# A change to a kernel

A Trainium2 kernel in raw Bass. Each change is traced through the code before it is run; then its result is given, and at the end why.

## The inputs

From the reference program:

~~~python
D_MODEL = 1024
BATCH = 1
SEQ = 512
DEPTH = 1
HEAD_DIM = 128
N_HEADS = D_MODEL // HEAD_DIM
GDN_HEADS = N_HEADS // 2
NSA_HEADS = N_HEADS - GDN_HEADS
GDN_WIDTH = GDN_HEADS * HEAD_DIM
NSA_WIDTH = NSA_HEADS * HEAD_DIM
GDN_CONV = 4
GDN_CHUNK = 64
CMP_BLOCK = 32
CMP_STRIDE = 16
SEL_BLOCK = 64
N_SELECT = 16
WINDOW = 512
Q_BLOCK = 128
D_FF = 2816
FFN_CONV = 3
N_GATES = 3
IN_SPLITS = (GDN_WIDTH, GDN_WIDTH, GDN_WIDTH, GDN_WIDTH, GDN_HEADS, GDN_HEADS,
             NSA_WIDTH, HEAD_DIM, HEAD_DIM, HEAD_DIM, HEAD_DIM, HEAD_DIM, HEAD_DIM,
             N_GATES * NSA_HEADS)
N_IN = 4 * GDN_WIDTH + 2 * GDN_HEADS + NSA_WIDTH + 6 * HEAD_DIM + N_GATES * NSA_HEADS
EPS = 1e-6
NEG_INF = -1e30
FORCE_BONUS = 1e4
CHUNK = 64
N_META = 16
META_PAD = (CHUNK - N_META % CHUNK) % CHUNK
RMS_EPS = 1e-6
GLA_HEADS = 4
GLA_DK = D_MODEL // 8
GLA_DV = D_MODEL // 4
GLA_GATE_RANK = 16
GLA_GATE_NORM = 16.0
GLA_QK = GLA_HEADS * GLA_DK
GLA_VW = GLA_HEADS * GLA_DV
def setup_inputs(seed=0):
    out = dict(first_inputs(seed))
    for name, value in second_inputs(seed + 1).items():
        if name != "x":
            out[name + "_2"] = value
    return out
def setup_inputs(seed=0):
    import zlib
    import numpy as np
    out = dict(_drawn_inputs(seed))
    spreads = {}
    factors = {'norm1_w': 4.274,
     'gdn_out_norm_w': 5.154,
     'nsa_q_norm_w': 8.0,
     'nsa_k_norm_cmp': 29.367,
     'nsa_k_norm_slc': 8.0,
     'nsa_k_norm_win': 8.0,
     'cmp_k_pos': 8.0,
     'cmp_v_pos': 61.259,
     'norm2_w': 3.692,
     'ffn_conv_b': 3.82,
     'gla_b_gate_2': 2.83,
     'gla_norm_w_2': 98.561,
     'ssd_d_2': 200.0,
     'ssd_norm_w_2': 182.304,
     'ln_final_w_2': 22.825,
     'ln_mix_w_2': 3.583,
     'ssd_conv_b_2': 32.753,
     'ln_ffn_w_2': 64.0}
    for name, (base, spread) in spreads.items():
        noise = np.random.default_rng([zlib.crc32(name.encode()), seed]).standard_normal(out[name].shape)
        drawn = base * np.exp(spread * noise) if base else spread * noise
        out[name] = __import__('jax').numpy.asarray(drawn.astype(out[name].dtype))
    for name, factor in factors.items():
        out[name] = (out[name] * factor).astype(out[name].dtype)
    return out
~~~

## The kernel

This version passes the check below. Parts that the changes do not touch are left out, as marked.

~~~python
import concourse.bass as bass
from concourse import mybir
from contextlib import ExitStack
F32 = mybir.dt.float32
R32 = mybir.dt.float32r
U32 = mybir.dt.uint32
ALU = mybir.AluOpType
ACT = mybir.ActivationFunctionType
AX = mybir.AxisListType
M, A_, S_ = ALU.mult, ALU.add, ALU.subtract
NEG = -1e30
EPS = 1e-6
class Mark:
    def __init__(self, name, sem, base):
        self.name, self.sem, self.base = name, sem, base
class Line:
    def __init__(self, e):
        self.e, self.met, self.sent, self.end = e, {}, {}, None
    def wait_ge(self, mark, v):
        v += mark.base
        if v > self.met.get(mark.sem.name, 0):
            self.e.wait_ge(mark.sem, v)
            self.met[mark.sem.name] = v
    def then_inc(self, ins, mark):
        ins.then_inc(mark.sem, 1)
        self.sent[mark.name] = self.sent.get(mark.name, 0) + 1
        self.end = (mark, self.sent[mark.name])
    def settle(self):
        self.wait_ge(*self.end)
CHAINS = [
    [("ada_w", 2), ("w1", 24), ("at_s", 48), ("kV_mm", 3), ("ff", 68), ("qk_mm", 12), ("glo_mm", 2), ("vt_mm", 16),
     ("gk_t", 4), ("up_mm", 8), ("dt_mm", 1), ("x_mm", 48), ("gb_mm", 8), ("usk", 12), ("us", 8), ("w2", 8),
     ("wq_mm", 16), ("sco_mm", 16), ("u_t", 128), ("v_mm", 63), ("vd", 8)],
    [("ada", 22), ("G_mm", 5), ("vm_mm", 4), ("gkd_mm", 4), ("t_mm", 16), ("ijw_mm", 4)],
    [("cmp_h", 4), ("tm_mm", 5), ("g0_mm", 26), ("co_mm", 4), ("gS0_mm", 4), ("dt_c", 2), ("dt_e", 1), ("z_mm", 32),
     ("ab_mm", 112)],
    [("u_mm", 15), ("at_t", 48), ("go_mm", 4), ("gat_mm", 4), ("tM_mm", 4)],
    [("u_all", 15), ("g1_mm", 26), ("wS_mm", 3), ("ga_mm", 16), ("tB_mm", 4)],
    [("me_mm", 1), ("cmp2", 2), ("dc_mm", 2), ("g2_mm", 26), ("go_all", 4), ("gS_mm", 16), ("tBm_mm", 4)],
    [("at_pv", 16), ("go_mm2", 8), ("ss_mm", 32)],
    [("g3_mm", 26), ("gsq_mm", 4), ("cb_mm", 4)],
    [("gall", 4), ("sg_mm", 16)],
    [("scv", 1), ("st_sq", 40)],
    [("hi", 32), ("sco", 16), ("ge_u", 128)],
    [("sc_end", 9), ("wex", 4), ("ph", 64)],
    [("cvs", 12), ("dc_a", 4), ("at_ex", 48), ("c_o", 4), ("fs", 22), ("qk_a", 4), ("vt", 16), ("ga", 16), ("pj_x",
     48), ("gbs", 8), ("mh", 8), ("stg", 112)],
    [("hid", 2), ("me_a", 2), ("g0_sc", 6), ("go_sq", 4), ("fhi", 22), ("gln", 2), ("ge", 8), ("oh", 8), ("dt_x",
     3), ("pj_z", 32)],
    [("me_sq", 1), ("u_sq", 15), ("at_pt", 48), ("go_rt", 4), ("ge_x", 4), ("cv2s", 24)],
    [("u_sr", 5), ("g1_sc", 6), ("go_hi", 4), ("gk_x", 4), ("pj_t", 16)],
    [("w1a", 10), ("g0_ex", 1), ("g2_sc", 6), ("go_c", 8), ("pj_tM", 4)],
    [("at_hi", 16), ("gsq", 8), ("pj_tB", 4)],
    [("g1_ex", 1), ("g3_sc", 6), ("grt", 4), ("pj_tBm", 4)],
    [("g2_ex", 1), ("g3_ex", 1), ("sga", 16)],
    [("ve", 1356), ("fin", 8)],
    [("ada_sum", 22), ("go_rc", 4), ("r1", 8), ("fc", 44), ("qk_v", 8), ("glo", 2), ("G", 5), ("vm", 4), ("gk_m",
     4), ("om", 8), ("up", 8), ("raw0", 2), ("dt_v", 2), ("ctm", 8), ("gm", 8), ("r2", 8), ("pq", 16), ("seld", 8),
     ("gw", 64), ("fr", 8)],
    [("mods", 1), ("nq", 32), ("wdf", 4), ("pl", 64)],
    [("h", 32), ("wsel", 4)],
    [("ve_end", 9), ("ijw", 4)],
    [("w1v", 2), ("blk", 2), ("u_rc", 5), ("at_mx", 48), ("state", 3), ("go_lo", 4), ("fg", 22), ("gcum", 1),
     ("gkn", 4), ("ol", 8), ("cv2", 24), ("ml", 8), ("ab", 112)],
    [("cv", 12), ("tm", 5), ("at_p", 48), ("c_vn", 3), ("flo", 22), ("ge_d", 4), ("dt_av", 1), ("xe", 32)],
    [("u_fin", 15), ("at_lo", 16), ("go_m", 4), ("rd", 16), ("gk_d", 4), ("ss", 32)],
    [("me_v", 2), ("kc", 2), ("me_h", 1), ("g0_dv", 20), ("ge_n", 4), ("pj_cb", 4)],
    [("dc_v", 3), ("g1_dv", 20), ("gk_c", 4), ("xd", 16)],
    [("g0_rd", 1), ("g2_dv", 20), ("gkd", 4), ("yi", 16)],
    [("g1_rd", 1), ("g3_dv", 20), ("gS0", 4), ("yp", 16)],
    [("g2_rd", 1), ("g3_rd", 1), ("gat", 4), ("yv", 16)],
    [("gS", 28), ("mrc", 4)],
    [("grc", 4), ("dgd", 4)],
    [("grs", 4), ("yl", 16)],
]
class Sems:
    def __init__(self, nc, ctx):
        self.made = {}
        for row in CHAINS:
            sem, base = ctx.enter_context(nc.semaphore(row[0][0])), 0
            for name, n in row:
                self.made[name] = Mark(name, sem, base)
                base += n
        self.nc, self.ctx = nc, ctx
    def __call__(self, name):
        if name not in self.made:
            self.made[name] = Mark(name, self.ctx.enter_context(self.nc.semaphore(name)), 0)
        return self.made[name]
def weave(*gens):
    gens = [[g, n, 0.0] for g, n in gens]
    while gens:
        for x in list(gens):
            x[2] += x[1]
            while x[2] >= 1:
                x[2] -= 1
                if next(x[0], 0) == 0:
                    gens.remove(x)
                    break
                yield
def together(*gens):
    for _ in weave(*gens):
        pass
def in_turn(*gens):
    alive = list(gens)
    while alive:
        for x in list(alive):
            if next(x, 0) == 0:
                alive.remove(x)
            yield
def ts(e, out, a, s1, op0, s2=None, op1=None):
    if op1 is None:
        return e.tensor_scalar(out, a, s1, None, op0)
    return e.tensor_scalar(out, a, s1, s2, op0, op1)
def stt(e, out, a, x, b, op0, op1):
    return e.scalar_tensor_tensor(out=out, in0=a, scalar=x, in1=b, op0=op0, op1=op1)
def bc(ap, n):
    a = ap.unsqueeze(2)
    return a.to_broadcast([a.shape[0], a.shape[1], n])
def rep(ap, n):
    a = ap.unsqueeze(1)
    return a.to_broadcast([a.shape[0], n, a.shape[2]])
def flat(ap):
    return ap.rearrange("p a b -> p (a b)")
def quad(ap):
    return ap.rearrange("p (a b) -> p a b", a=4)
CONST = {}
GT = 64
ND = 512 - GT
def const_array():
    import numpy as np
    CONST.clear()
    p = np.arange(128)[:, None]
    i = np.arange(128)[None, :]
    ch = (p // 64) == (i // 64)
    parts = [("ident", p == i), ("ones", np.ones((128, 128))), ("upper", p <= i),
             ("cum64", ch & (p <= i)), ("same64", ch)]
    for l in range(7):
        s = 1 << l
        low, high = (p, i) if l == 0 else (i, p)
# ... lines 140 to 149 left out
    parts.append(("iota", np.broadcast_to(i, (128, 128))))
# ... lines 151 to 214 left out
def _build(nc, D, ctx):
# ... lines 216 to 219 left out
    C = {k: cst[:, o:o + n] for k, (o, n) in CONST.items()}
# ... lines 221 to 239 left out
    ident = C["ident"]
# ... lines 241 to 258 left out
    with ExitStack() as ar:
# ... lines 260 to 280 left out
        with ExitStack() as a2:
# ... lines 282 to 285 left out
            PC = sb("PC", [32, 128], F32, a2)
# ... lines 287 to 375 left out
    with ExitStack() as ar:
        s_ = sb("s_", [128, 16, 128], F32, ar)
        sr = sb("sr", [128, 256], F32, ar)
        top = sb("top", [128, 16, 16], F32, ar)
# ... lines 380 to 383 left out
        paf = sb("paf", [128, 2, 128], F32, ar)
# ... lines 385 to 391 left out
    cand = eq = s_[:, :, :].rearrange("p (h x) k -> p h (x k)", h=8)
    with ExitStack() as ar:
# ... lines 394 to 406 left out
        fin = sb("fin", [128, 8, 512], F32, ar)
# ... lines 408 to 459 left out
    def end_sc(a):
        a.then_inc(a.e.activation(dots[:, 0:1], C["ones"][:, 0:1], ACT.Copy), s("sc_end"))
# ... lines 462 to 466 left out
    def mm(p, out, pairs, start=True, stop=True, check=True):
        for i, (l, r) in enumerate(pairs):
            ins = p.e.matmul(out, l, r, start=start and i == 0, stop=stop and i == len(pairs) - 1,
                             skip_group_check=not check)
        return ins
    def mm3(p, out, pairs, start=True, stop=True, check=True):
        each = []
        for (ah, al), (bh, bl) in pairs:
# ... lines 475 to 515 left out
    def column_sums(p, out, sq, start, stop=True):
        for j in range(4):
            ins = p.e.matmul(out[:, j:j + 1], sq[:, 128 * j:128 * j + 128], C["ones"][:, 0:1], start=start and j == 0,
                             stop=stop, skip_group_check=True)
        return ins
    def on_all_rows(p, out, r):
        for j in range(4):
            ins = p.e.matmul(out[:, 128 * j:128 * j + 128], r[:, j:j + 1].to_broadcast([128, 128]), ident, start=j == 0,
# ... lines 524 to 554 left out
    def norm_table(a):
        a.then_inc(a.e.activation(dots[:, 0:1], C["ones"][:, 0:1], ACT.Sqrt), s("sc"))
# ... lines 557 to 568 left out
    def norm_roots(a, i, src):
# ... lines 570 to 574 left out
        a.then_inc(a.e.activation(dots[:, 0:1], C["ones"][:, 0:1], ACT.Sqrt), s("sc"))
# ... lines 576 to 592 left out
    def norm_ve(v, i, src, wcol, shift=None, out=None):
# ... lines 594 to 603 left out
        for k in range(8):
            if out is not None:
                v.then_inc(stt(v.e, out[:, k, :], src[:, k, :], wcol[:, k:k + 1], bank[6][:, :], M, M), s("fin"))
# ... lines 607 to 632 left out
    def ada_pe(p, i):
        p.wait_ge(s("ada_sum"), ada_at[i])
        for j in range(2):
            c = 2 * i + j
            ins = mm(p, pm[:, c:c + 1], [(mod_acc(i)[:, 128 * j:128 * j + 128], C["ones"][:, 0:1])], check=False)
# ... lines 638 to 696 left out
    def units_pe(p, x):
# ... lines 698 to 700 left out
        for j in range(lo, hi):
# ... lines 702 to 705 left out
            else:
                ins = p.e.matmul(bank[7][0:T, c:c + 1], rs[j % 4][:, 0:T], C["ones"][:, 0:1], start=True, stop=True)
            p.then_inc(ins, s("u_mm"))
    def units_all(p, x):
        lo, hi = UNITS[x]
        p.wait_ge(s("u_sr"), x + 1)
        for j in range(lo, hi):
# ... lines 713 to 717 left out
            else:
                ins = p.e.matmul(bank[4 + j % 3][:, 0:T], ur[0:T, c:c + 1].to_broadcast([T, 128]), ident[0:T, 0:T],
# ... lines 720 to 767 left out
    def blocks_ve(v, c):
# ... lines 769 to 773 left out
        v.then_inc(v.e.tensor_tensor(blk[:, 0:16, :], src[:, :, 0:31], bc(pos[:, 0:16], 31), A_), s("ve"))
        v.then_inc(v.e.tensor_tensor(blk[:, 16:32, :], src[:, :, 1:32], bc(pos[:, 16:32], 31), A_), s("blk"))
# ... lines 776 to 779 left out
    def decay_pe(p):
# ... lines 781 to 783 left out
        p.then_inc(mm(p, bank[3][:, 0:16], [(C["upper"], g16)], check=False), s("dc_mm"))
        p.then_inc(mm(p, bank[3][:, 16:32], [(C["ones"], g16)], check=False), s("dc_mm"))
# ... lines 786 to 803 left out
    def decay_ve(v):
# ... lines 805 to 808 left out
        v.then_inc(v.e.tensor_tensor(u, gA, rep(cc["dtb1"], 4), A_), s("dc_v"))
# ... lines 810 to 813 left out
        v.then_inc(v.e.tensor_tensor(g, u, rep(nA[:, :], 4), M), s("dc_v"))
# ... lines 815 to 825 left out
    def meta_pe(p):
        p.wait_ge(s("me_sq"), 1)
        for k in range(8):
            ins = p.e.matmul(bank[7][:, 64:80], C["ones"], nmt[:, k, :], start=k == 0, stop=k == 7, skip_group_check=True)
# ... lines 830 to 1041 left out
    def lane_pe(p, j):
# ... lines 1043 to 1045 left out
        for i, what in enumerate(LANE):
# ... lines 1047 to 1052 left out
            elif what == "g":
                ins = four(p, ps, lambda h: [(sm["g"][:, j, h:h + 1].to_broadcast([128, 128]), C["upper"])])
            elif what == "beta":
                ins = four(p, ps, lambda h: [(sm["beta"][:, j, h:h + 1].to_broadcast([128, 128]), ident)])
# ... lines 1057 to 1106 left out
    def lane_ve(v, j):
        t, dv = chunk(j), s(f"g{j}_dv")
        ps = quad(bank[j][:, :])
        tt = v.e.tensor_tensor
# ... lines 1111 to 1113 left out
        for i, what in enumerate(LANE):
# ... lines 1115 to 1120 left out
            if what == "beta":
                v.then_inc(tt(AT, ps, Y, M), dv)
                v.then_inc(tt(Y, Y, rep(C["upper"], 4), M), s("ve"))
# ... lines 1124 to 1126 left out
            elif what == "qk":
# ... lines 1128 to 1130 left out
                v.then_inc(tt(XT, AT, rep(C["lvl0"], 4), M), s("ve"))
                v.settle()
                v.then_inc(tt(XT, rep(ident, 4), XT, S_), s(f"g{j}_rd"))
            elif what[0] == "Y":
                v.then_inc(tt(Y, ps, rep(C["lvl" + what[1]], 4), M), dv)
# ... lines 1136 to 1212 left out
        tt = v.e.tensor_tensor
# ... lines 1214 to 1266 left out
    def attn_pe(p):
        for n in range(51):
            if n < 48:
# ... lines 1270 to 1275 left out
                if br == 0:
                    ins = p.e.matmul(ps[:, 0:31], ident, C["cmpadd"][:, 31 * mt:31 * mt + 31], start=False, stop=True,
                                     skip_group_check=True)
                else:
                    ins = p.e.matmul(ps[:, L - 128:L], ident, C["causal"], start=False, stop=True, skip_group_check=True)
# ... lines 1281 to 1293 left out
            if n >= 5 and n % 3 == 2:
# ... lines 1295 to 1302 left out
                pairs = [(vcmp[0:31, :], PC[0:31, 0:128])]
                pairs += [(tm[:, j, 128 * b:128 * b + 128], PT[b][:, 128 * j:128 * j + 128])
                          for b in range(2) for j in range(mt + 1)]
                p.then_inc(mm(p, pm[:, 128:256], pairs, check=False), s("at_pv"))
# ... lines 1307 to 1337 left out
    def attn_ve(v):
# ... lines 1339 to 1343 left out
        for n in range(51):
# ... lines 1345 to 1347 left out
                v.then_inc(v.e.tensor_reduce(s4[:, 0:1], ps[:, 0:span_of(n)], AX.X, ALU.max), s("ve"))
                v.settle()
                v.then_inc(ts(v.e, s4[:, 1:2], s4[:, 0:1], -1e25, ALU.max, -SCL, M), s("at_mx"))
            if 1 <= n < 49:
# ... lines 1352 to 1360 left out
                if br == 0:
                    ins = stt(v.e, P[:, 0:31], P[:, 0:31], s4[:, 3:4], C["cmpmul"][:, 31 * mt:31 * mt + 31], M, M)
# ... lines 1363 to 1592 left out
                v.then_inc(v.e.tensor_copy(km[:, n - 4, :], ps[:, 0:16]), s("ve"))
# ... lines 1594 to 1634 left out
    def logs_ve(v):
# ... lines 1636 to 1643 left out
        for h in range(4):
            v.then_inc(v.e.tensor_tensor_scan(G[:, h, :], C["notfirst"], lt[:, 512 * h:512 * h + 512], 0.0, M, A_),
                       s("ve"))
        for h in range(4):
            ins = v.e.tensor_tensor_scan(Gm[:, h, :], C["ones"][:, 0:16], ltm[:, 16 * h:16 * h + 16], 0.0, M, A_)
# ... lines 1649 to 1665 left out
    def gprep_ve(v, h):
        tt = v.e.tensor_tensor
# ... lines 1668 to 1679 left out
        v.then_inc(v.e.tensor_copy(glg[h % 2][:, :].unsqueeze(2), by8(eG)[:, :, 63:64]), s("ve"))
        v.settle()
        v.then_inc(tt(by8(eN), Gh3[:, :, 63:64].to_broadcast([128, 8, 64]), Gh3, S_), s("ge_d"))
# ... lines 1683 to 1812 left out
    def gscan_ve(v):
# ... lines 1814 to 1820 left out
        for h in range(5):
# ... lines 1822 to 1826 left out
            if here:
                v.wait_ge(s("gkd_mm"), h + 1)
                v.then_inc(ts(v.e, kdt[:, 0, :], bank[2][:, :], C["col01"][:, 0:1], M), s("ve"))
                v.then_inc(ts(v.e, kdt[:, 1, :], bank[2][:, :], C["col01"][:, 1:2], M), s("gkd"))
# ... lines 1831 to 1964 left out
    def project_pe(p, T):
# ... lines 1966 to 1973 left out
        if T == 6:
            p.wait_ge(s("up"), 8)
            p.wait_ge(s("dt_av"), 1)
            p.then_inc(mm(p, bank[3][:, 0:160], [(C["cum64"], flat(av[:, :, :]))], check=False), s("dt_c"))
            p.then_inc(mm(p, bank[3][:, 160:320], [(C["same64"], flat(av[:, :, :]))], start=False, check=False), s("dt_c"))
            p.then_inc(mm(p, bank[5][:, 0:256], [(C["ones"], al2)]), s("dt_e"))
# ... lines 1980 to 2120 left out
    def project_ve(v, T):
        tt = v.e.tensor_tensor
# ... lines 2123 to 2147 left out
        if 20 <= T <= 80 and i == 0:
            v.wait_ge(s("cb_mm"), g)
            v.then_inc(tt(sets[(g - 1) % 2]["cb"][:, :, :], quad(bank[2][:, :]), rep(C["same64"], 4), M), s("pj_cb"))
    def decays_ve(v, T):
        tt = v.e.tensor_tensor
        x = dtx.rearrange("p (a b) -> p a b", a=5)
        a2 = al2.rearrange("p (a b) -> p a b", a=4)
        if T == 1:
# ... lines 2156 to 2159 left out
            v.then_inc(tt(dtt[:, 0:4, :], bank[4][:, 0:128].rearrange("p (a b) -> p a b", a=4), rep(cc["dtb2"], 4), A_),
                       s("ve"))
            v.then_inc(tt(dtt[0:16, 4, :], bank[4][0:16, 128:160], cc["dtb2"][0:16, :], A_), s("dt_v"))
        if T == 4:
# ... lines 2164 to 2167 left out
            v.then_inc(tt(av[:, 0:4, :], dtt[:, 0:4, :], rep(eac[:, 1, :], 4), M), s("ve"))
            v.then_inc(tt(av[0:16, 4, :], dtt[0:16, 4, :], eac[0:16, 1, :], M), s("ve"))
            v.settle()
            v.then_inc(ts(v.e, a2[:, :, 0:32], av[:, 0:4, :], C["col01"][:, 0:1], M), s("ve"))
            v.then_inc(ts(v.e, a2[:, :, 32:64], av[:, 0:4, :], C["col01"][:, 1:2], M), s("dt_av"))
        if T == 7:
            v.wait_ge(s("dt_c"), 2)
            v.then_inc(v.e.tensor_copy(flat(ac[:, :, :]), bank[3][:, 0:160]), s("ve"))
# ... lines 2176 to 2178 left out
        if T == 10:
# ... lines 2180 to 2183 left out
            v.then_inc(ts(v.e, t8[:, :, 0, :], x[:, 0:4, :], C["col01"][:, 0:1], M), s("ve"))
            v.then_inc(ts(v.e, t8[:, :, 1, :], x[:, 0:4, :], C["col01"][:, 1:2], M), s("ve"))
            v.then_inc(v.e.tensor_copy(te[:, 8, :], x[:, 4, :]), s("ve"))
    def scan_pe(p, t, o):
# ... lines 2188 to 2206 left out
        elif o == 0:
# ... lines 2208 to 2213 left out
            for q in range(2):
                for h in range(4):
                    hx = 8 * g + 4 * q + h
                    ins = mm(p, bank[3 + q][:, 128 * h:128 * h + 128],
                             [(av[:, j, hx:hx + 1].to_broadcast([128, 128]), C["cum64"])], start=h == 0, check=False)
# ... lines 2219 to 2281 left out
    def scan_ve(v, t, o):
# ... lines 2283 to 2285 left out
        tt = v.e.tensor_tensor
        def add(c):
# ... lines 2288 to 2291 left out
            v.then_inc(tt(by_h(s1), by_h(s0), bc(eal[:, c, hs], 64), M), s("ve"))
# ... lines 2293 to 2295 left out
        def weigh(c):
            if 8 * g + c >= 1:
                v.wait_ge(s("ss_mm"), 8 * g + c)
            v.then_inc(tt(by_h(xe[(c + 1) % 2][:, :]), by_h(xsg[:, j, :]), bc(te[:, c, hs], 64), M), s("xe"))
        if o == -3 and j == 0:
# ... lines 2301 to 2304 left out
            v.then_inc(tt(by_h(xe[0][0:16, :]), by_h(xsm), bc(te[0:16, 8, hs], 64), M), s("xe"))
# ... lines 2306 to 2317 left out
        elif o == 2:
            v.wait_ge(s("sge"), t + 1)
            v.then_inc(tt(sg[:, :, :], sg[:, :, :], rep(cb[:, j, :], 8), M), s("ve"))
            v.then_inc(tt(by_h(xd[:, :]), by_h(xsg[:, j, :]), bc(dtt[:, j, hs], 64), M), s("xd"))
        elif o == 3:
            v.wait_ge(s("pi_mm"), 8 * g + 2 * j + 2)
            v.then_inc(tt(by_h(yt[:, :]), by_h(bank[6][:, :]), bc(eac[:, j, hs], 64), M), s("yi"))
            if t:
                v.wait_ge(s("msq"), t)
            v.then_inc(tt(by_h(zt[:, :]), by_h(xsg[:, j, :]), bc(cc["dsk"][:, hs], 64), M), s("ve"))
# ... lines 2328 to 2344 left out
        elif o == 7 and j == 3:
# ... lines 2346 to 2348 left out
            v.then_inc(tt(dg[:, :, :], rep(ident, 4), bc(ms[:, 32 + 4 * g:36 + 4 * g], 128), M), s("dgd"))
# ... lines 2350 to 2440 left out
        tt = v.e.tensor_tensor
# ... lines 2442 to 2453 left out
            v.then_inc(tt(m, m, ya2[:, n, :], A_), s("gm"))
            if n:
                lower(n - 1)
            if n == 5:
                next_low(v, "upssd", 6)
        lower(7)
        next_low(v, "upssd", 7)
        v.wait_ge(s("x2"), 16)
        for n in range(8):
            v.wait_ge(s("w2"), n + 1)
            v.then_inc(tt(x2[:, n, :], x2[:, n, :], ob[n][:, :], A_), s("r2"))
            norm_add(v, 3, n - 1)
            if n in (1, 3, 5):
                next_low(v, "wout2", n // 2)
        norm_mean(v, 3)
        next_low(v, "wout2", 3)
        norm_ve(v, 3, x2, cc["lnffn"])
        end_ve(v)
    def score_pe(p):
        run(dense(p, "wq", 0, 16, 2, 8, hk, h_ready(3), lambda n: bank[n % 4][:, :],
                  lambda n: (s("pq"), n - 3) if n >= 4 else None, s("wq_mm"), 0))
        sk = take(p, "subk", 0)[:, 0:2048].rearrange("p (a n) -> p a n", a=16)
        p.wait_ge(s("pq"), 16)
        for j in range(4):
            for q in range(4):
                if j:
                    p.wait_ge(s("sco"), 4 * j + q - 3)
                for x in range(4):
                    n = 4 * q + x
                    ins = mm(p, bank[4 + q][:, 128 * x:128 * x + 128], [(pqT[:, n, 128 * j:128 * j + 128], sk[:, n, :])],
                             start=x == 0, check=False)
                p.then_inc(ins, s("sco_mm"))
        gone("subk", 0, s("sco_mm"), 16)
    def score_sc(a):
        for i in range(8):
            next_high(a, "wq", i)
        arrive(a, 8)
        a.wait_ge(s("xsp"), 32)
        for j in range(4):
            for q in range(4):
                a.wait_ge(s("sco_mm"), 4 * j + q + 1)
                if j >= 2:
                    a.wait_ge(s(f"ssp{j % 2}"), 16)
                a.then_inc(a.e.activation(ssg[j % 2][:, 512 * q:512 * q + 512], bank[4 + q][:, :], ACT.Copy), s("sco"))
        end_sc(a)
    def score_ve(v):
        arrive(v, 8)
        for n in range(16):
            v.wait_ge(s("wq_mm"), n + 1)
            v.then_inc(v.e.tensor_copy(pqT[:, n, :], bank[n % 4][:, :]), s("pq"))
            if n % 2:
                next_low(v, "wq", n // 2)
        end_ve(v)
    def top_idle():
        for _ in range(3 + 8 + 1 + 8 + 1 + 6 + 1):
            yield
    def top_sc(a, j):
        w3 = sel[:, 2, :].rearrange("p (h k) -> p h k", h=8)
        for _ in range(3 + 8 + 1 + 8 + 1 + 6):
            yield
        a.wait_ge(s("wdf"), j + 1)
        a.then_inc(a.e.activation(w3, w3, ACT.Exp), s("wex"))
        yield
    def top_ve(v, j):
        tt = v.e.tensor_tensor
        def top16(vals, idx, src, scratch):
            v.settle()
            v.then_inc(v.e.max(vals[:, 0:8], src), s("ve"))
            v.settle()
            v.then_inc(v.e.max_index(idx[:, 0:8], vals[:, 0:8], src), s("ve"))
            v.then_inc(v.e.match_replace(scratch, vals[:, 0:8], src, -3e38), s("ve"))
            v.settle()
            v.then_inc(v.e.max(vals[:, 8:16], scratch), s("ve"))
            v.settle()
            v.then_inc(v.e.max_index(idx[:, 8:16], vals[:, 8:16], scratch), s("ve"))
        for _ in range(3):
            yield
        v.wait_ge(s("sload"), 16 * (j + 1))
        for n in range(16):
            top16(top[:, n, :], tix[:, n, :], s_[:, n, :], sr[:, 0:128])
# ... lines 2534 to 2542 stand in the diff
        for h in range(8):
            top16(best[:, h, :], pix[:, h, :], cand[:, h, :], sr[:, :])
            yield
        for x, (op, by) in enumerate(((ALU.logical_shift_right, 4), (ALU.bitwise_and, 15))):
            v.settle()
            v.then_inc(ts(v.e, pa[:, :, :], pix[:, :, :], by, op), s("ve"))
            v.settle()
            v.then_inc(v.e.tensor_copy(paf[:, x, :], flat(pa[:, :, :])), s("ve"))
# ... lines 2551 to 2565 stand in the diff
            v.settle()
            v.then_inc(v.e.tensor_reduce(sel[:, c, :], eq[:, :, :].rearrange("p h (k a) -> p (h k) a", a=16), AX.X, A_),
                       s("seld"))
            yield
        w3 = sel[:, 2, :].rearrange("p (h k) -> p h k", h=8)
        v.then_inc(tt(w3, best[:, :, :], best[:, :, 0:1].to_broadcast([128, 8, 16]), S_), s("wdf"))
        v.wait_ge(s("wex"), j + 1)
        v.then_inc(v.e.tensor_reduce(red8[:, 0, :], w3, AX.X, A_), s("ve"))
        v.settle()
        v.then_inc(v.e.reciprocal(red8[:, 1, :], red8[:, 0, :]), s("ve"))
        v.settle()
        v.then_inc(tt(w3, w3, bc(red8[:, 1, :], 16), M), s("wsel"))
        if j == 0:
            v.then_inc(stt(v.e, gsel[0:GT, 0, :], sel[0:GT, 0, :], 128.0, sel[0:GT, 1, :], M, A_), s("gsel"))
            v.wait_ge(s("wsel"), 1)
            v.then_inc(v.e.tensor_copy(gsel[0:GT, 1, :].bitcast(F32), sel[0:GT, 2, :]), s("gsel"))
        yield
    def top_sy(y, j):
        if j:
            y.wait_ge(s("seld"), 2 * j)
        else:
            arrive(y, 9)
            y.wait_ge(s("ssp0"), 32)
            y.wait_ge(s("ssp1"), 32)
        y.e.dma_start(s_[:, :, :], sd_[j].rearrange("p (a b) -> p a b", a=16)).then_inc(s("sload").sem, 16)
        yield from top_idle()
    def quads(j):
        return [(32 * j + q - 16, q) for q in range(16 if j == 0 else 0, 32)]
    WST = 256, 192
    def hot_pe(p, j):
        yield
        yield
        p.wait_ge(s("wsel"), j + 1)
        if j:
            p.wait_ge(s("ijw"), j)
        for c in range(3):
            ins = tr(p, bank[4][:, 128 * c:128 * c + 128], sel[:, c, :])
        p.then_inc(ins, s("ijw_mm"))
        yield
        yield
        yield
        for t, q in quads(j):
            if t >= 3:
                p.wait_ge(s("stg"), t - 2)
            p.wait_ge(s("ab"), t + 1)
            for z in range(4):
                ins = mm(p, bank[5 + t % 3][:, 128 * z:128 * z + 128], [(Ah[t % 3][:, z, :], Bh[t % 3][:, z, :])],
                         start=z == 0, check=False)
            p.then_inc(ins, s("ab_mm"))
            yield
        yield
    def hot_sc(a, j):
        for _ in range(5):
            yield
        for t, q in quads(j):
            b, place = t // 16, stage[t // 16 % 2]
            if b >= 2:
                a.wait_ge(s(f"wst{b % 2}"), 64 * (b // 2))
            a.wait_ge(s("ab_mm"), t + 1)
            a.then_inc(a.e.activation(place[:, :, 4 * (q % 16):4 * (q % 16) + 4].rearrange("p j t -> p t j"),
                                      quad(bank[5 + t % 3][:, :]), ACT.Copy), s("stg"))
            yield
        yield
    def hot_ve(v, j):
        for _ in range(3):
            yield
        v.wait_ge(s("ijw_mm"), j + 1)
        if j:
            v.wait_ge(s("ab"), 32 * j - 16)
        v.then_inc(v.e.tensor_copy(flat(ijw[:, :, :]), bank[4][:, 0:384]), s("ijw"))
        v.settle()
        for t, q in quads(j):
            if t >= 3:
                v.wait_ge(s("ab_mm"), t - 2)
            v.e.tensor_tensor(Bh[t % 3][:, :, :], rep(C["iota"], 4), bc(ijw[:, 1, 4 * q:4 * q + 4], 128), ALU.is_equal)
            for z in range(4):
                k = 4 * q + z
                ins = v.e.tensor_scalar(Ah[t % 3][:, z, :], C["iota"], ijw[:, 0, k:k + 1], ijw[:, 2, k:k + 1],
                                        ALU.is_equal, M)
            v.then_inc(ins, s("ab"))
# ... lines 2646 to 2661 left out
    def choose(top, hot, start):
        yield from top(0)
        for j in range(3):
            yield from weave((hot(j), 1), (top(j + 1), 0.75))
# ... lines 2666 to 2873 left out
    def v_ve(v):
# ... lines 2875 to 2888 left out
        norm_ve(v, 4, x3, cc["lnfin"], out=fin)
    def v_sy(y):
# ... lines 2891 to 2896 left out
        for d in range(8):
            y.wait_ge(s("fin"), d + 1)
            y.e.dma_start(D["out"][:, d, :], fin[:, d, :]).then_inc(s("out").sem, 16)
# ... lines 2900 to 3139 left out
~~~

## The check

Each version is built for the chip and then run in the instruction-level simulator with its race detector on. The run must end, and the outputs must be finite and agree with the reference within bounds. A version can fail by a data race, a semaphore race, a deadlock, NaN or inf, wrong values, a read of memory that it has not written, or a refusal by the build. The simulator fills memory that was never written with NaN and refuses most reads of bytes that still belong to an earlier tile. The race detector takes semaphore waits and drains, with what follows from them, as order. Queue order serves between TensorE's matmuls and transposes, except in the row-tile case below; on another engine it does not order a compute instruction's write after an earlier compute instruction's read, whatever the distance. It also counts as data races, when nothing orders them, two engines on one PSUM bank and 32-partition quadrant, reads included; two matmuls from different row tiles of one tiling mode into one bank and quadrant; and two Pool instructions in which different Q7 cores both read or both write the same 16 partitions, the cores being counted from each operand's start partition. A wait on an engine's compute instruction covers its earlier compute instructions. Most reads of SBUF or PSUM bytes last written under another tensor's name are refused, padding included.

## Change 1, to the kernel above

~~~diff
--- before.py
+++ after.py
@@ -2534,9 +2534,10 @@
             if n % 2:
                 yield
         v.settle()
-        for h in range(8):
-            v.then_inc(tt(cand[:, h, :].rearrange("p (a b) -> p a b", a=16), bc(top[:, 2 * h, :], 16),
-                          rep(top[:, 2 * h + 1, :], 16), A_), s("ve"))
+        pairs = top[:, :, :].rearrange("p (h c) k -> p h c k", c=2)
+        v.then_inc(tt(cand[:, :, :].rearrange("p h (a b) -> p h a b", a=16),
+                      pairs[:, :, 0, :].unsqueeze(3).to_broadcast([128, 8, 16, 16]),
+                      pairs[:, :, 1, :].unsqueeze(2).to_broadcast([128, 8, 16, 16]), A_), s("ve"))
         v.settle()
         v.then_inc(v.e.tensor_copy(top[:, :, :], tix[:, :, :]), s("ve"))
         yield
@@ -2551,15 +2552,12 @@
         yield
         for c in range(2):
             v.settle()
-            for h in range(8):
-                e3 = eq[:, h, :].rearrange("p (k a) -> p k a", k=16)
-                v.then_inc(tt(e3, bc(paf[:, c, 16 * h:16 * h + 16], 16), rep(C["iota"][:, 0:16], 16), ALU.is_equal),
-                           s("ve"))
+            places = eq[:, :, :].rearrange("p h (k a) -> p (h k) a", a=16)
+            v.then_inc(tt(places, bc(paf[:, c, :], 16), rep(C["iota"][:, 0:16], 128), ALU.is_equal), s("ve"))
             yield
             v.settle()
-            for h in range(8):
-                e3 = eq[:, h, :].rearrange("p (k a) -> p k a", k=16)
-                v.then_inc(tt(e3, e3, rep(top[:, 2 * h + c, :], 16), M), s("ve"))
+            e4 = eq[:, :, :].rearrange("p h (k a) -> p h k a", k=16)
+            v.then_inc(tt(e4, e4, pairs[:, :, c, :].unsqueeze(2).to_broadcast([128, 8, 16, 16]), M), s("ve"))
             yield
             if j and c == 0:
                 v.wait_ge(s("ijw_mm"), j)
~~~

### Trace

1. The diff, hunk by hunk.
 - Hunk 1 adds the view `pairs` of `top`, and replaces eight `cand` adds (one per head, each incrementing `ve`) by one add over [128, 8, 16, 16] that increments `ve` once.
 - Hunk 2a replaces eight `is_equal` instructions into `eq` by one over [128, 128, 16].
 - Hunk 2b replaces eight in-place multiplies of `eq` by one over [128, 8, 16, 16].
 - 2a and 2b run for c = 0 and c = 1, on the Vector queue in SBUF, and increment `ve`. No PSUM bank, allocation, or `CHAINS` row is altered.

2. Shapes of the new add. `top` is [128, 16, 16], so `pairs` is [128, 8, 2, 16] with free steps 32, 16, 1. `pairs[:, :, 0, :]` is [128, 8, 16]. With `unsqueeze(3)` and the broadcast its free steps are 32, 1, 0. The second operand, with `unsqueeze(2)`, has steps 32, 0, 1. For head h they start at rows 2h and 2h+1, so element (a, b) is top[2h, a] + top[2h+1, b], exactly the old sum. The output is `cand` [128, 8, 256] split into 16 by 16, with steps 256, 16, 1. Is a three-free-dimension operand legal? The Trainium skill's page on DVE scalar operands names the tensor-tensor layout as three 3-D patterns, and its SBUF page takes partitions from dim 0, which is untouched here. Three free dimensions fit. Both inputs lie in one tensor from partition 0, so their start quadrants agree.

3. Shapes of the comparison. `places` merges h (step 256, count 8) with k (step 16, count 16) into 128 rows of step 16, since 16 * 16 = 256. The unchanged reduction uses the same merge. `bc(paf[:, c, :], 16)` takes a [128, 128] slice to [128, 128, 16]. Row 16h+k receives paf[c, 16h+k], as before. `rep(C["iota"][:, 0:16], 128)` is [128, 128, 16] with steps 0, 1. First row 0 (h=0, k=0), middle row 68 (h=4, k=4) and last row 127 (h=7, k=15) all match the old per-head indices.

4. Shapes of the multiply. `e4` is [128, 8, 16, 16]; `pairs[:, :, c, :]` broadcast over k gives top[2h+c, a]. `pairs` is only a view, and `top` by then holds `tix` converted, written by `v.e.tensor_copy(top[:, :, :], tix[:, :, :])`. The old code read the same bytes under the same name at the same moment. Values are preserved, and input and output coincide element for element.

5. Does merging lose any ordering? The add has `v.settle()` in front and another before the copy that overwrites `top`. For c=0, a settle precedes the comparison, covering the last `paf` write, and another precedes the multiply. A settle precedes the reduction that reads `eq`. For c=1, the leading settle covers the previous reduction's read before `eq` is rewritten. `hot_ve` may interleave at a yield, but `settle` then waits on the newest increment of the same engine, and that covers earlier Vector instructions. No new data race appears here.

6. How many increments disappear? `then_inc` adds 1 to the physical semaphore for each call. Old counts per `top_ve` call: 8 for the adds, and (8 + 8) * 2 = 32 for comparisons and multiplies, total 40. New: 1 + (1 + 1) * 2 = 5. The difference is 35. `choose` runs `top(0)` and then `top(j + 1)` for j = 0, 1, 2, so four calls: 4 * 35 = 140 fewer `ve` increments.

7. Does anything depend on the absolute total of `ve`? Local settles use `self.sent`, which counts what was really issued while the program is written, so they adapt. But `CHAINS` holds `[("ve", 1356), ("fin", 8)]`. `Sems` gives both marks one semaphore: `ve` has base 0, and `fin` has base 1356. `Line.wait_ge` executes `v += mark.base`, while `then_inc` just increments the shared semaphore by 1. The base is a literal and the diff leaves it.

8. Was 1356 the exact old total? The parts that increment `ve` are partly left out, so a direct sum cannot be formed. The passing version bounds it. Its last output wait is `y.wait_ge(s("fin"), 8)`, physically 1364, supplied by `ve` plus 8 `fin` increments, so the old total was at least 1356. If it had exceeded 1356, the wait for `fin` 1 at 1357 could be met by a `ve` increment before the first `fin` write, so the output DMA could read `fin` unwritten. That would be a race in a version stated to pass. Both bounds give 1356.

9. Run the new end by hand. After all `ve` work the semaphore is 1356 - 140 = 1216. `norm_ve(v, 4, x3, cc["lnfin"], out=fin)` issues eight `fin` increments: 1217 after the first, 1224 after the last. `v_sy` first waits for d=0: 0 + 1 + 1356 = 1357. The counter peaks at 1224. No other mark shares this chain row, so nothing supplies the missing 133. The wait is never met.

10. Could an earlier wait fail instead? The marks `seld`, `wdf`, `wex`, `wsel`, `gsel`, `ijw` and `ab` keep their increments, because the changed instructions all carried `ve`. Other chain rows do not contain `ve`. `ve` settles use real counts. Everything up to the last norm therefore proceeds, and the first stuck instruction is the queue's wait before `dma_start(D["out"][:, 0, :], ...)`.

11. Weighing. The merged operands look legal and compute the same numbers, and the settles still order them. The certain fault on every schedule is the stale base: the sync queue waits for 1357 on a semaphore that stops at 1224. The forecast is a hang at the output stores.

Verdict before the run: it deadlocks (chance of passing: 3 in 100).

### Result

The version deadlocked.

~~~text
DeadlockException: Deadlock detected!
simulate(): machine quiescent with 5 timeline(s) still parked — deadlock:
  Core 0: SP is stuck at I-28298 (DMACopy, kernel.py:2897): ve (Sem120) is 1224 and must be >= 1357. Everything found on this core that adds to it has run; DVE I-26994 (TensorScalarPtr, kernel.py:115) is the last in program order.
  Core 0: DVE is stuck at I-28324 (EventSemaphore, just after kernel.py:115): barrier_Pool_Activation_PE_DVE_SP_release (Sem97) is 0 and must be >= 1. PL I-28329 (EventSemaphore) would add 4, but comes 1 instruction after I-28328, where PL is stuck.
  Core 0: PL is stuck at I-28328 (EventSemaphore, just after kernel.py:2769): barrier_Pool_Activation_PE_DVE_SP_gather (Sem96) is 3 and must be >= 4. SP I-28325 (Drain, just after kernel.py:2897) would add 1, but comes 9 instructions after I-28298, where SP is stuck.
  Core 0: ACT is stuck at I-28320 (EventSemaphore, just after kernel.py:560): barrier_Pool_Activation_PE_DVE_SP_release (Sem97) is 0 and must be >= 1. PL I-28329 (EventSemaphore) would add 4, but comes 1 instruction after I-28328, where PL is stuck.
  Core 0: PE is stuck at I-28322 (EventSemaphore, just after kernel.py:523): barrier_Pool_Activation_PE_DVE_SP_release (Sem97) is 0 and must be >= 1. PL I-28329 (EventSemaphore) would add 4, but comes 1 instruction after I-28328, where PL is stuck.
~~~

## Trying a fix

Step 9 of the trace found this fault: SP's wait at kernel.py:2897 needs 1357, which is 1 plus the stale base 1356, while `ve` ends at 1216 and the eight `fin` increments stop at 1224. The row in `CHAINS` has to carry the new total, 1356 - 140 = 1216.

~~~diff
--- before.py
+++ after.py
@@ -54,5 +54,5 @@
     [("g1_ex", 1), ("g3_sc", 6), ("grt", 4), ("pj_tBm", 4)],
     [("g2_ex", 1), ("g3_ex", 1), ("sga", 16)],
-    [("ve", 1356), ("fin", 8)],
+    [("ve", 1216), ("fin", 8)],
     [("ada_sum", 22), ("go_rc", 4), ("r1", 8), ("fc", 44), ("qk_v", 8), ("glo", 2), ("G", 5), ("vm", 4), ("gk_m",
      4), ("om", 8), ("up", 8), ("raw0", 2), ("dt_v", 2), ("ctm", 8), ("gm", 8), ("r2", 8), ("pq", 16), ("seld", 8),
~~~

With base 1216 the eight output waits ask for 1217 to 1224, exactly what the `fin` increments supply after the last `ve` increment. The observed final 1224 confirms the count, so neither a hang nor an early store should follow. All other engines had reached the closing barrier, so the merged instructions built and ran. What remains is a wrong value or a check at the end that the deadlock hid; the traced shapes make that unlikely. Chance of passing: 95 in 100.

The patched version passed the check.

The run confirms that base 1216 lets the run end with outputs in bounds, and so that the merged operands build and compute acceptable values in the simulator; the patched version was not run on a chip. The patch cures the fault: each `fin` wait again counts the write to `fin` that its store reads. It adds no order and gives up no part of the change. The base stays a literal that another edit can leave stale.

## Why change 1 failed

The rule comes from `Sems` and `Line`: marks in one `CHAINS` row share a semaphore, so a wait on a mark stands for that mark's own count when the literal base equals the increments issued under the marks before it and those increments come first. A base above that total asks for more increments than the wait means, and the wait is never met where they do not exist. A base below it lets the wait be met early, which races only where nothing else orders the accesses. Before the change the literal matched, by the inference of step 8, so each output wait was both reachable and late enough. A chip would be harmed as well, though not run there: the Trainium skill's page on hangs lists unsatisfiable semaphore waits as a cause.

The trace in hindsight. The forecast was right, and steps 6 to 9 decided it.

Step 8 could not sum the total because lines that increment `ve` are left out. It inferred 1356 from the stated pass of the original version. Step 6 took four calls from the printed part of `choose`, with lines after it left out. The message's 1224 agrees with the two together, since 1224 − 8 + 140 = 1356, and the pass of the patched version with base 1216 agrees again. Step 10 expected the output wait to be the first to fail, and the message names it. The patched version keeps the merged operands, so the doubts of steps 2 to 5 about their build, values and order are settled for this check.

To carry over. When instructions that increment a shared semaphore are merged, added or removed, recount the increments over all calls, and compare the new total with every literal base placed after it on that semaphore.
